# Layer-0 start-up: a second landing buffer for the key/value/gate weight units, all x tiles loaded and paced from the sync queue, and early weight splits reordered on ScalarE and VectorE

A Trainium2 kernel in raw Bass, reviewed for correctness before it was run.

## The reference

~~~python
import jax, jax.numpy as jnp
from jax import lax
import numpy as np
D_MODEL = 1024
BATCH = 1
SEQ = 1024
DEPTH = 2
DEC_BATCH = 8
DEC_SEQ = 16
PAST_LEN = 256
CHUNK = 64
HEAD_DIM = 64
D_MIX = D_MODEL
D_CONV = D_MIX // 4
CONV_WIDTH = 3
D_ATTN = D_MIX // 2
ATTN_HEADS = D_ATTN // HEAD_DIM
KV_HEADS = 2
GQA_GROUP = ATTN_HEADS // KV_HEADS
D_KV = KV_HEADS * HEAD_DIM
WINDOW = 128
WIN_CHUNKS = WINDOW // CHUNK
ROPE_DIM = HEAD_DIM // 4
ROPE_THETA = 500000.0
D_GMLP = D_MIX // 4
GMLP_HEADS = D_GMLP // HEAD_DIM
GMLP_CHUNK = 128
D_FF = 4 * D_MODEL
D_IN_PROJ = 3 * D_CONV + D_ATTN + 2 * D_KV + 2 * D_GMLP
EPS = 1e-6
kernel_name = "hymba_style_streaming_conv_swa_gmlp"
def rms_norm(x, g):
    xf = x.astype(jnp.float32)
    y = xf * lax.rsqrt(jnp.mean(xf * xf, axis=-1, keepdims=True) + EPS)
    return (y * g.astype(jnp.float32)).astype(x.dtype)
def layer_norm(x, g, b):
    xf = x.astype(jnp.float32)
    mu = jnp.mean(xf, axis=-1, keepdims=True)
    xc = xf - mu
    y = xc * lax.rsqrt(jnp.mean(xc * xc, axis=-1, keepdims=True) + EPS)
    return (y * g.astype(jnp.float32) + b.astype(jnp.float32)).astype(x.dtype)
def partial_rope(x, pos):
    half = ROPE_DIM // 2
    inv_freq = jnp.power(ROPE_THETA, -jnp.arange(half, dtype=jnp.float32) * 2.0 / ROPE_DIM)
    ang = pos.astype(jnp.float32)[:, None] * inv_freq[None, :]
    cos = jnp.cos(ang)[:, None, :].astype(x.dtype)
    sin = jnp.sin(ang)[:, None, :].astype(x.dtype)
    x1, x2, rest = x[..., :half], x[..., half:ROPE_DIM], x[..., ROPE_DIM:]
    return jnp.concatenate([x1 * cos - x2 * sin, x2 * cos + x1 * sin, rest], axis=-1)
def band_mask(q_pos, k_pos):
    qc = q_pos[..., :, None] // CHUNK
    kp = k_pos[..., None, :]
    kc = kp // CHUNK
    return (kp >= 0) & (kc <= qc) & (qc - kc < WIN_CHUNKS)
def sink_softmax(scores, mask, sinks):
    s = jnp.where(mask, scores.astype(jnp.float32), -jnp.inf)
    sink = sinks.astype(jnp.float32).reshape(KV_HEADS, GQA_GROUP)[:, :, None, None]
    m = jnp.maximum(jnp.max(s, axis=-1, keepdims=True), sink)
    e = jnp.exp(s - m)
    return e / (jnp.sum(e, axis=-1, keepdims=True) + jnp.exp(sink - m))
def attn_prompt(q, k, v, sinks):
    B, S = q.shape[:2]
    nc = S // CHUNK
    qb = q.reshape(B, nc, CHUNK, KV_HEADS, GQA_GROUP, HEAD_DIM)
    padw = ((0, 0), ((WIN_CHUNKS - 1) * CHUNK, 0), (0, 0), (0, 0))
    kp = jnp.pad(k, padw).reshape(B, nc + WIN_CHUNKS - 1, CHUNK, KV_HEADS, HEAD_DIM)
    vp = jnp.pad(v, padw).reshape(B, nc + WIN_CHUNKS - 1, CHUNK, KV_HEADS, HEAD_DIM)
    kb = jnp.concatenate([kp[:, j:j + nc] for j in range(WIN_CHUNKS)], axis=2)
    vb = jnp.concatenate([vp[:, j:j + nc] for j in range(WIN_CHUNKS)], axis=2)
    cidx = jnp.arange(nc, dtype=jnp.int32)[:, None]
    q_pos = cidx * CHUNK + jnp.arange(CHUNK, dtype=jnp.int32)[None, :]
    k_pos = (cidx - (WIN_CHUNKS - 1)) * CHUNK + jnp.arange(WIN_CHUNKS * CHUNK, dtype=jnp.int32)[None, :]
    mask = band_mask(q_pos, k_pos)[None, :, None, None]
    scores = jnp.einsum('bcqkgd,bcjkd->bckgqj', qb, kb) * (HEAD_DIM ** -0.5)
    p = sink_softmax(scores, mask, sinks)
    o = jnp.einsum('bckgqj,bcjkd->bcqkgd', p.astype(v.dtype), vb)
    return o.reshape(B, S, D_ATTN)
def attn_sample(q, k_all, v_all, q_pos, k_pos, sinks):
    B, S = q.shape[:2]
    qg = q.reshape(B, S, KV_HEADS, GQA_GROUP, HEAD_DIM)
    scores = jnp.einsum('bqkgd,bjkd->bkgqj', qg, k_all) * (HEAD_DIM ** -0.5)
    p = sink_softmax(scores, band_mask(q_pos, k_pos), sinks)
    o = jnp.einsum('bkgqj,bjkd->bqkgd', p.astype(v_all.dtype), v_all)
    return o.reshape(B, S, D_ATTN)
def short_conv(z, prev, w):
    S = z.shape[1]
    zp = jnp.concatenate([prev, z], axis=1)
    y = w[0] * zp[:, 0:S]
    for j in range(1, CONV_WIDTH):
        y = y + w[j] * zp[:, j:j + S]
    return y, zp[:, S:]
def spatial_gating(u, v_n, w_s, b_s):
    B, S = u.shape[:2]
    nc = -(-S // GMLP_CHUNK)
    vb = jnp.pad(v_n, ((0, 0), (0, nc * GMLP_CHUNK - S), (0, 0)))
    vb = vb.reshape(B, nc, GMLP_CHUNK, GMLP_HEADS, HEAD_DIM)
    blk = jnp.arange(GMLP_CHUNK, dtype=jnp.int32) // CHUNK
    w_m = jnp.where(blk[None, :] <= blk[:, None], w_s, 0)
    mixed = jnp.einsum('gij,bcjgd->bcigd', w_m, vb) + b_s.T[None, None, :, :, None]
    mixed = mixed.reshape(B, nc * GMLP_CHUNK, D_GMLP)[:, :S]
    return u * mixed
def trunk_layer(x, pos, conv_prev, kv_cache, w_norm1, w_in, w_conv, sinks, ln_g, ln_b,
                w_s, b_s, g_grp, w_out, w_norm2, w_ff1, w_ff2):
    B, S = x.shape[:2]
    h = rms_norm(x, w_norm1)
    proj = jnp.einsum('bsd,de->bse', h, w_in)
    splits = [D_CONV, 2 * D_CONV, 3 * D_CONV, 3 * D_CONV + D_ATTN, 3 * D_CONV + D_ATTN + D_KV,
              3 * D_CONV + D_ATTN + 2 * D_KV, 3 * D_CONV + D_ATTN + 2 * D_KV + D_GMLP]
    a, gc, gb, q, k, v, u, vg = jnp.split(proj, splits, axis=-1)
    z, conv_state = short_conv(gc * a, conv_prev, w_conv)
    y_conv = gb * z
    q = partial_rope(q.reshape(B, S, ATTN_HEADS, HEAD_DIM), pos)
    k = partial_rope(k.reshape(B, S, KV_HEADS, HEAD_DIM), pos)
    v = v.reshape(B, S, KV_HEADS, HEAD_DIM)
    if kv_cache is None:
        y_attn = attn_prompt(q, k, v, sinks)
    else:
        k_cache, v_cache = kv_cache
        w_buf = k_cache.shape[1]
        k_pos = jnp.concatenate([PAST_LEN - w_buf + jnp.arange(w_buf, dtype=jnp.int32), pos])
        y_attn = attn_sample(q, jnp.concatenate([k_cache, k], axis=1),
                             jnp.concatenate([v_cache, v], axis=1), pos, k_pos, sinks)
    u = jax.nn.gelu(u, approximate=False)
    vg = layer_norm(jax.nn.gelu(vg, approximate=False), ln_g, ln_b)
    y_gmlp = spatial_gating(u, vg, w_s, b_s)
    mix = jnp.concatenate([rms_norm(y_conv, g_grp[:D_CONV]),
                           rms_norm(y_attn, g_grp[D_CONV:D_CONV + D_ATTN]),
                           rms_norm(y_gmlp, g_grp[D_CONV + D_ATTN:])], axis=-1)
    x = x + jnp.einsum('bse,ed->bsd', mix, w_out)
    h2 = rms_norm(x, w_norm2)
    ff = jnp.square(jax.nn.relu(jnp.einsum('bsd,df->bsf', h2, w_ff1)))
    x = x + jnp.einsum('bsf,fd->bsd', ff, w_ff2)
    return x, conv_state, k, v, vg
def setup_inputs(seed: int = 0) -> dict:
    key = jax.random.key(seed)
    ks = jax.random.split(key, 20)
    f32 = jnp.float32
    def nrm(k, shape, s):
        return jax.random.normal(k, shape, f32) * s
    w_buf = min(WINDOW, PAST_LEN)
    return {
        "x_prompt": nrm(ks[0], (BATCH, SEQ, D_MODEL), 1.0),
        "x_sample": nrm(ks[1], (DEC_BATCH, DEC_SEQ, D_MODEL), 1.0),
        "cache_conv": nrm(ks[2], (DEPTH, DEC_BATCH, CONV_WIDTH - 1, D_CONV), 1.0),
        "cache_k": nrm(ks[3], (DEPTH, DEC_BATCH, w_buf, KV_HEADS, HEAD_DIM), 1.0),
        "cache_v": nrm(ks[4], (DEPTH, DEC_BATCH, w_buf, KV_HEADS, HEAD_DIM), 1.0),
        "w_norm1": 1.0 + nrm(ks[5], (DEPTH, D_MODEL), 0.02),
        "w_in": nrm(ks[6], (DEPTH, D_MODEL, D_IN_PROJ), D_MODEL ** -0.5),
        "w_conv": nrm(ks[7], (DEPTH, CONV_WIDTH, D_CONV), CONV_WIDTH ** -0.5),
        "attn_sinks": nrm(ks[8], (DEPTH, ATTN_HEADS), 1.0),
        "gmlp_ln_g": 1.0 + nrm(ks[9], (DEPTH, D_GMLP), 0.02),
        "gmlp_ln_b": nrm(ks[10], (DEPTH, D_GMLP), 0.02),
        "w_spatial": nrm(ks[11], (DEPTH, GMLP_HEADS, GMLP_CHUNK, GMLP_CHUNK), GMLP_CHUNK ** -0.5),
        "b_spatial": 1.0 + nrm(ks[12], (DEPTH, GMLP_HEADS, GMLP_CHUNK), 0.1),
        "w_group_norm": 1.0 + nrm(ks[13], (DEPTH, D_MIX), 0.02),
        "w_out": nrm(ks[14], (DEPTH, D_MIX, D_MODEL), D_MIX ** -0.5),
        "w_norm2": 1.0 + nrm(ks[15], (DEPTH, D_MODEL), 0.02),
        "w_ff1": nrm(ks[16], (DEPTH, D_MODEL, D_FF), D_MODEL ** -0.5),
        "w_ff2": nrm(ks[17], (DEPTH, D_FF, D_MODEL), D_FF ** -0.5),
        "w_norm_final": 1.0 + nrm(ks[18], (D_MODEL,), 0.02),
    }
def reference(x_prompt, x_sample, cache_conv, cache_k, cache_v, w_norm1, w_in, w_conv, attn_sinks,
              gmlp_ln_g, gmlp_ln_b, w_spatial, b_spatial, w_group_norm, w_out, w_norm2, w_ff1, w_ff2,
              w_norm_final):
    s_p = x_prompt.shape[1]
    s_d = x_sample.shape[1]
    pos_p = jnp.arange(s_p, dtype=jnp.int32)
    pos_d = PAST_LEN + jnp.arange(s_d, dtype=jnp.int32)
    keep = min(WINDOW, s_p)
    xp, xd = x_prompt, x_sample
    conv_p, k_p, v_p, conv_d, k_d, v_d, g_d = [], [], [], [], [], [], []
    for l in range(DEPTH):
        wl = (w_norm1[l], w_in[l], w_conv[l], attn_sinks[l], gmlp_ln_g[l], gmlp_ln_b[l],
              w_spatial[l], b_spatial[l], w_group_norm[l], w_out[l], w_norm2[l], w_ff1[l], w_ff2[l])
        zeros_prev = jnp.zeros((xp.shape[0], CONV_WIDTH - 1, D_CONV), xp.dtype)
        xp, cs, kn, vn, _ = trunk_layer(xp, pos_p, zeros_prev, None, *wl)
        conv_p.append(cs)
        k_p.append(kn[:, s_p - keep:])
        v_p.append(vn[:, s_p - keep:])
        xd, cs, kn, vn, vgn = trunk_layer(xd, pos_d, cache_conv[l], (cache_k[l], cache_v[l]), *wl)
        conv_d.append(cs)
        k_d.append(kn)
        v_d.append(vn)
        g_d.append(vgn)
    y_prompt = rms_norm(xp, w_norm_final)
    y_sample = rms_norm(xd, w_norm_final)
    return (y_prompt, y_sample, jnp.stack(conv_p), jnp.stack(k_p), jnp.stack(v_p),
            jnp.stack(conv_d), jnp.stack(k_d), jnp.stack(v_d), jnp.stack(g_d))
_drawn_inputs = setup_inputs
def setup_inputs(seed=0):
    import zlib
    import numpy as np
    out = dict(_drawn_inputs(seed))
    spreads = {}
    factors = {'attn_sinks': 6.944,
     'gmlp_ln_g': 21.339,
     'gmlp_ln_b': 20.396,
     'w_group_norm': 2.885,
     'w_norm2': 2.678,
     'w_norm_final': 24.488}
    for name, (base, spread) in spreads.items():
        noise = np.random.default_rng([zlib.crc32(name.encode()), seed]).standard_normal(out[name].shape)
        drawn = base * np.exp(spread * noise) if base else spread * noise
        out[name] = __import__('jax').numpy.asarray(drawn.astype(out[name].dtype))
    for name, factor in factors.items():
        out[name] = (out[name] * factor).astype(out[name].dtype)
    return out
~~~

## The kernel before

This version passed the check below.

Parts that the change does not touch are left out, as marked.

~~~python
from contextlib import ExitStack
import numpy as np
import concourse.bass as bass
from concourse import mybir
F32 = mybir.dt.float32
F32R = mybir.dt.float32r
ALU = mybir.AluOpType
ACT = mybir.ActivationFunctionType
AX_X = mybir.AxisListType.X
P = 128
D = 1024
SEQ = 1024
DEPTH = 2
DEC_BATCH = 8
DEC_SEQ = 16
PAST_LEN = 256
CHUNK = 64
HD = 64
HEADS = 8
G4 = 4
D_FF = 4096
ROPE = 16
ROPE_THETA = 500000.0
EPS = 1e-6
T = (SEQ + DEC_BATCH * DEC_SEQ) // P
TS = T - 1
ROWS = T * P
KD = D // P
GROUPS = 3
GW = ROWS // GROUPS
FB = 16
SC = HD ** -0.5
KEYS_S = CHUNK + DEC_SEQ
LEAD = 3
MASKED = -3.0e38
COL_CONV, COL_Q, COL_KV, COL_U, COL_END = 0, 768, 1280, 1536, 2048
LAG = (1, 4)
U_KVG, U_U, U_CONV, U_Q, U_OUT, U_FF, U_END = 0, 8, 12, 24, 32, 48, 60
UNITS = U_END
RAW = 4
CHUNKS = 2 * FB
HALF = 4
ORDER = ("P1", "P2", "P5", "P6", "P3", "P7", "P4")
FGROUPS = FB // HALF
STAGES = FGROUPS * len(ORDER)
OPS = HALF * STAGES
ROW_OPS = ("P5", "P7", "P6", "P3")
ROW_RAW = ("P1", "P2", "P4")
STORES = len(ROW_OPS) * FB
PAIRS = HALF * STAGES
SUMS = 4 * HALF * FGROUPS
CB = 3
SB = FB - CB
HR = ROWS // 2
HG = HR // 2
FORD = ("P1", "P2", "P5", "P6", "P7", "P4", "P3")
PORD = ("P1", "P2", "P5", "P7", "P6", "P4", "P3")
FOPS = len(FORD) * SB
FBANK = {"P1": 6, "P2": 2, "P5": 4, "P6": 0, "P7": 6, "P4": 2, "P3": 0}
FRAW = {"P1": 0, "P2": 1, "P5": 0, "P6": 0, "P7": 2, "P4": 1, "P3": 3}
FSUM = {"P5": 1, "P7": 2, "P6": 3, "P4": 4}
FACC = {"C11": 1, "U2": 2, "U3": 3, "C22": 4, "U4": 5, "C21": 6, "C12": 7}
class Signal:
    def __init__(self, nc, ctx, name, plan, now, by=1, primed=None):
        self.base = 0 if primed is None else 1
        self.sem = ctx.enter_context(nc.semaphore(name))
# ... lines 67 to 79 left out
    def before(self, key):
        assert self.base
        return self.sem, self.now["l"] * self.plan.get(key, self.by) + self.base
class Primed:
    def __init__(self, nc, ctx, name, primed):
        self.sem = ctx.enter_context(nc.semaphore(name))
# ... lines 86 to 88 left out
def program(nc, io, plan):
# ... lines 90 to 93 left out
    with ExitStack() as ctx:
        cursor = [16512]
        def place(name, shape, dt=F32, at=None):
# ... lines 97 to 100 left out
            return nc.alloc_sbuf_tensor_at(name, shape, dt, offset=at, align_bytes=16)
        wh = place("w_hi", [P, 8, 512], F32R)
        wl = place("w_lo", [P, 8, 512], F32R)
        raw = place("w_raw", [P, RAW, 512])
        base_n = cursor[0]
        xn = place("xn", [P, 2, D])
        gN = place("gN", [P, D])
        base_r = cursor[0]
        cursor[0] += 6144
        base_x = cursor[0]
        x = place("x", [P, T, D])
        h_all = place("h_all", [P, 2, KD, ROWS], F32R)
        hTh, hTl = h_all[:, 0], h_all[:, 1]
        base_u = cursor[0]
        q = place("q", [P, 4, ROWS], at=base_u)
        row_op = place("row_op", [P, 3, 2, 512], F32R, at=base_u + 18432)
        ygT = place("ygT", [P, 2, ROWS], at=base_u)
        kT = place("kT", [P, ROWS], at=base_u + 9216)
        v_sb = place("v_sb", [P, T, P], at=base_u + 13824)
        yc = place("yc", [P, 2, ROWS], at=base_u + 18432)
        base_c = base_u + 27648
        aT = place("aT", [P, ROWS], at=base_c)
        zT = place("zT", [P, 2 + SEQ + DEC_BATCH * (2 + DEC_SEQ)], at=base_c + 4608)
        qn = place("qn", [P, 512], at=base_c)
        qT = place("qT", [P, G4 * P], at=base_c + 2048)
        yat = place("yat", [P, G4, P], at=base_c + 4096)
        sq6 = place("sq6", [P, 6, P], at=base_c + 6144)
        cursor[0] = base_c + 9296
        S = place("S", [P, 2, HEADS * P], at=base_n)
        pT = place("pT", [P, HEADS * P], at=base_n + 8192)
        kc = place("kc", [P, 4, P], at=base_n + 2048)
        ccin = place("ccin", [16, 256], at=base_n + 4096)
        cs_out = place("cs_out", [DEC_BATCH, 2, 256], at=base_n + 5120)
        cp_out = place("cp_out", [2, 256], at=base_n + 4096)
        utmp = place("utmp", [P, 2, GW], at=base_n + 8192)
        squares = place("squares", [P, D], at=base_u + 25600)
        kn = place("kn", [P, 2, P], at=base_u + 29696)
        vn = place("vn", [P, 3, 256], at=base_u + 30720)
        wnat = place("wnat", [P, 4, P], at=base_u + 33792)
        base_h = base_u - 2 * KD * ROWS * 4
        ring_all = place("ring_all", [P, 2, KD, ROWS], F32R, at=base_h)
        b_all = place("b_all", [P, 2, KD, ROWS], at=base_h)
# ... lines 143 to 151 left out
        ring = [place("ring0", [P, HALF, 2, 512], F32R, at=base_n)[:],
                ring_all[:, :, 0:4, 0:512].rearrange("p h j n -> p j h n"),
                ring_all[:, :, 4:8, 0:512].rearrange("p h j n -> p j h n"),
                place("ring3", [P, HALF, 2, 512], F32R, at=base_u + 9216)[:]]
        y_rows = [b_all[:, h, k:k + 2, 0:512] for h in range(2) for k in range(0, KD, 2)]
        y_rows.append(xn[:, 0, :].rearrange("p (k n) -> p k n", k=2))
# ... lines 158 to 205 left out
        ps = ctx.enter_context(nc.psum_tensor("ps", [P, 8, 512], F32))
        ff_ops = nc.dram_tensor("ff_ops", [DEPTH, len(ROW_OPS), FB, P, 2, 512], F32).ap()
        ff_raw = nc.dram_tensor("ff_raw", [DEPTH, len(ROW_RAW), FB, P, 512], F32).ap()
        x_kept = nc.dram_tensor("x_kept", [DEPTH, T, P, D], F32).ap()
        ff_last = nc.dram_tensor("ff_last", [DEPTH, FB, P, 2, 2, P], F32).ap()
        now = {"l": 0}
        primed = []
        def sig(name, by=1, primed=None):
            return Signal(nc, ctx, name, plan, now, by, primed)
        def plain(name):
            return ctx.enter_context(nc.semaphore(name))
        x_in = [plain(f"x_in{t}") for t in range(T)]
        const_in = plain("const_in")
        ident_set = plain("ident_set")
        const_set = plain("const_set")
        tables_in = plain("tables_in")
        raw_in = [plain(f"raw_in{s}") for s in range(RAW)]
        w_hi_done = plain("w_hi_done")
        w_ready = Primed(nc, ctx, "w_ready", primed)
        w_used = Primed(nc, ctx, "w_used", primed)
        h1_full = plain("h1_full")
        relu_done = Primed(nc, ctx, "relu_done", primed)
        q_done = plain("q_done")
        row_sums, row_hi, row_lo = plain("row_sums"), plain("row_hi"), plain("row_lo")
        row_sent = [plain(f"row_sent{n}") for n in range(3)]
        f_in = [plain(f"f_in{n}") for n in range(4)]
        f_sum, f_hi, f_lo, f_used = plain("f_sum"), plain("f_hi"), plain("f_lo"), plain("f_used")
        f_acc, f_relu, t1_set = plain("f_acc"), plain("f_relu"), plain("t1_set")
        s_raw, s_hi, s_lo = plain("s_raw"), plain("s_hi"), plain("s_lo")
        x_saved = plain("x_saved")
        x_back = [plain(f"x_back{n}") for n in range(2)]
        raw_sent = [plain(f"raw_sent{n}") for n in range(2)]
        ring_hi, ring_lo = plain("ring_hi"), plain("ring_lo")
# ... lines 239 to 299 left out
        OUT, LAST_OUT = out_table()
# ... lines 301 to 339 left out
            return now["l"] * PAIRS + HALF * n + p + 1
        def kind_of(n):
            return ORDER[n % len(ORDER)]
        def sum_count(grp, which, j):
            return now["l"] * SUMS + (grp * 4 + which) * HALF + j + 1
        def pair_bank(n, p):
            return (6, 7, 4, 5, 0, 1)[(HALF * n + p) % 6]
        def final_order(layers):
            return (0, 1, 2, 3, 8, 4, 5, 6, 7) if layers == DEPTH else tuple(range(T))
        def slot_free(i, l):
            j = i - 8
            return l * (j + 1 + U_END) if j < 0 else l * UNITS + j + 1
        def raw_landed(n):
            attn = [u for u in range(U_OUT, U_OUT + 16) if (u - U_OUT) // 4 % 2]
            halves = len([u for u in attn if u <= n and u % RAW == n % RAW])
            return 16 * (now["l"] * (UNITS // RAW + 8 // RAW) + n // RAW + 1 + halves)
        def released(i):
            return w_used.count(now["l"] * UNITS + (i + 1))
        def early_splits(l, t):
            return ({1: (4, 5, 6, 7)} if l == 0 else {1: (0,), 2: (1,), 3: (2, 3), 4: (4, 5, 6, 7)}).get(t, ())
        def norm_banks(w, t):
            first = (0, 2)[t % 2] if w == 1 else (6, 4)[t % 2]
            return first, first + 1
        def gain_of(i):
            if not U_OUT <= i < U_OUT + 16:
                return None
            part, j = (i - U_OUT) // 4 % 2, (i - U_OUT) % 4
            k = 2 + j if part else (0, 1, 6, 7)[j]
            return gcT[:, k:k + 1]
        def ids_of_w1(b):
            return U_FF + 4 * b
        def load_x(engine, tiles):
            for t in tiles:
                src = x_prompt[0, tile(t), :] if t < TS else x_sample.rearrange("b s d -> (b s) d")
                engine.dma_start(x[:, t, :], src).then_inc(x_in[t], 16)
        @block.sync
        def _(sp):
            load_x(sp, (0,))
            sp.dma_start(gN[:], w_norm1[0:1, :].broadcast_to([P, D])).then_inc(*g1_in.tick(None))
            in_rows = w_in.rearrange("l d e -> (l d) e")
            out_rows = w_out.rearrange("l d e -> (l d) e")
            in_k = w_in.rearrange("l (k p) e -> (l k) p e", p=P)
            ff1_k = w_ff1.rearrange("l (k p) e -> (l k) p e", p=P)
            def load(dst, src, signal, key=None):
                sp.dma_start(dst, src, allow_slow_non_contiguous=True).then_inc(*signal.tick(key))
            def gate_tables():
                l = now["l"]
                load(lng[:], ln_g[bass.ds(l, 1), :].broadcast_to([P, 256]), gate_in)
                load(lnb[:], ln_b[bass.ds(l, 1), :].broadcast_to([P, 256]), gate_in)
                for g in range(4):
                    load(bspT[64 * (g % 2):64 * (g % 2) + 64, g // 2, :],
                         b_spatial[l, g:g + 1, :].broadcast_to([64, P]), gate_in, "last")
                load(wnat[:], w_spatial[l].rearrange("g i j -> i g j"), gate_in, "wnat")
            def unit(n, shift, dst, src):
                l, s = now["l"], n % RAW
                if isinstance(shift, int) and n < RAW:
                    sp.wait_ge(*w_ready.count(l * (UNITS + n - RAW + 1)))
                else:
                    sp.wait_ge(*w_ready.count(l * UNITS + shift + (n - RAW + 1)))
                sp.dma_start(dst, src).then_inc(raw_in[s], 16)
            def rows_unit(n, shift, rows, r0, c0, cols):
                s = n % RAW
                unit(n, shift, raw[:, s, 0:cols], rows[bass.ds(r0, P), c0:c0 + cols])
# ... lines 403 to 427 left out
            def rows_stored(grp):
# ... lines 429 to 433 left out
                sp.wait_ge(last_sent, 16 * (now["l"] * FB + HALF * (grp + 1)))
            def load_w2(dst, name, grp, half, col):
                f0 = grp * HALF * 2 * P
                rows = w_ff2[now["l"], f0:f0 + HALF * 2 * P, col:col + 512].rearrange("(j h p) e -> h p j e", h=2, p=P)
                sp.dma_start(dst, rows[half]).then_inc(b_in[name], 16)
            def load_ring(n):
                grp = n // len(ORDER)
                if n >= 4:
                    sp.wait_ge(pair_done, pair_count(n - 4, HALF - 1))
                if kind_of(n) in ROW_RAW:
                    src = ff_raw[now["l"], ROW_RAW.index(kind_of(n)), grp * HALF:(grp + 1) * HALF]
                    sp.dma_start(ring[n % 4][:, :, 1, :].bitcast(F32), src.rearrange("j p n -> p j n")).then_inc(
                        ring_in[n % 4], 16)
                    return
                src = ff_ops[now["l"], ROW_OPS.index(kind_of(n)), grp * HALF:(grp + 1) * HALF]
                for h in range(2):
                    sp.dma_start(ring[n % 4][:, :, h, :].bitcast(F32),
                                 src[:, :, h, :].rearrange("j p n -> p j n")).then_inc(ring_in[n % 4], 16)
            def f_units(b):
                if b == CB:
                    sp.wait_ge(*w_ready.count((now["l"] + 1) * UNITS))
                else:
                    sp.wait_ge(f_lo, fop(b - 1, len(FORD) - 1))
                for j in range(4):
                    c, hk = divmod(j, 2)
                    k0, c0 = now["l"] * KD + 4 * hk, (2 * b + c) * P
                    sp.dma_start(raw[:, j, :].rearrange("p (k e) -> p k e", k=4),
                                 ff1_k[bass.ds(k0, 4), :, bass.ds(c0, P)].rearrange("k p e -> p k e")).then_inc(
                                     f_in[j], 16)
            def keep_x(t):
                sp.wait_ge(*out_acc.at((1, t, 1)))
                sp.dma_start(x_kept[now["l"], t], x[:, t, :]).then_inc(x_saved, 16)
            def bring_x(part):
                tiles = (slice(0, HALF), slice(HALF, T))[part]
                sp.dma_start(x[:, tiles, :], x_kept[now["l"], tiles].rearrange("t p d -> p t d")).then_inc(
                    x_back[part], 16)
            def load_last(grp):
                src = ff_last[now["l"], grp * HALF:(grp + 1) * HALF]
                sp.dma_start(ring_all[:, 0, 4:8, HR:HR + 512].bitcast(F32),
                             src.rearrange("j p h c n -> p j (h c n)")).then_inc(last_landed, 16)
            for l in range(DEPTH):
                now["l"] = l
                for k in range(KD):
                    if l == 0 and k == RAW:
                        load_x(sp, (2,))
                    unit(U_KVG + k, 0, raw[:, k % RAW, :].rearrange("p (a e) -> p a e", a=2),
                         in_rows[bass.ds(l * D + k * P, P), COL_KV:COL_END].rearrange("p (a e) -> p a e", e=256)[:, 0:3:2, :])
                if l == 0:
                    gate_tables()
                sp.wait_ge(*ws_done.at("act"))
                sp.nop(nofuse=True)
                sp.wait_ge(*ws_zero.at(None))
                sp.nop(nofuse=True)
                for b in range(DEC_BATCH):
                    load(wsS[16 * b:16 * b + 16, :, 16 * b:16 * b + 16], wsT[0:16, :, 0:16], diag_in, "last")
                for c in range(2):
                    for hk in range(2):
                        cols_unit(U_U + 2 * c + hk, 0, in_k, l * KD + 4 * hk, COL_U + c * P)
                for cb in range(6):
                    if cb == 0:
                        sp.wait_ge(*norm_T.at((1, TS)))
                        sp.nop(nofuse=True)
                        load(ccin[:], cache_conv[l].rearrange("b j c -> (b j) c"), mid_in)
                        for b in range(DEC_BATCH):
# ... lines 498 to 502 left out
                for k in range(KD):
                    rows_unit(U_Q + k, 0, in_rows, l * D + k * P, COL_Q, 512)
                sp.wait_ge(*mixed_full.at(TS))
                sp.nop(nofuse=True)
# ... lines 507 to 510 left out
                for n in range(2):
                    for part in range(2):
                        for j in range(4):
                            i = U_OUT + 8 * n + 4 * part + j
                            cols = slice(n * 512, n * 512 + 512)
                            s = i % RAW
                            if part == 1:
                                r0 = l * D + 256 + HD * j
                                unit(i, 0, raw[0:HD, s, :], out_rows[bass.ds(r0, HD), cols])
                                sp.dma_start(raw[HD:P, s, :], out_rows[bass.ds(r0 + HD * G4, HD), cols]).then_inc(
                                    raw_in[s], 16)
                            else:
# ... lines 523 to 588 left out
            for k, t in enumerate(final_order(DEPTH)):
                dst = y_prompt[0, tile(t), :] if t < TS else y_sample.rearrange("b s d -> (b s) d")
                sp.wait_ge(fin_y, k + 1)
                sp.dma_start(dst.rearrange("p (k n) -> p k n", k=2), y_rows[k]).then_inc(fin_out, 16)
            sp.wait_ge(fin_out, 16 * T)
        @block.gpsimd
        def _(pool):
# ... lines 596 to 603 left out
            def here():
                pool.nop(nofuse=True)
            def load(dst, src, signal, key=None):
                pool.dma_start(dst, src, allow_slow_non_contiguous=True).then_inc(*signal.tick(key))
            def powers():
                for t in range(T):
# ... lines 610 to 616 left out
            def next_power(layers, k):
                t = final_order(layers)[k]
                pool.wait_ge(next_ss, layers * T + k + 1)
                here()
                nc.gpsimd.tensor_scalar(ms[:, t:t + 1], ss[:, t:t + 1], 1.0 / D, EPS, ALU.mult,
# ... lines 622 to 634 left out
            for l in range(DEPTH):
# ... lines 636 to 653 left out
                for c in range(2):
                    load(wcT[:, c, :], w_conv[l, :, c * P:(c + 1) * P].rearrange("j p -> p j"),
                         layer_in)
                    load(gcT[:, c:c + 1], w_group[bass.ds(l, 1), c * P:(c + 1) * P].rearrange("l p -> p l"), layer_in)
                    load(gcT[:, 6 + c:7 + c], w_group[bass.ds(l, 1), 768 + c * P:768 + (c + 1) * P].rearrange("l p -> p l"),
                         layer_in)
                for g in range(2):
                    load(gcT[64 * g:64 * g + 64, 2:6],
                         w_group[bass.ds(l, 1), 256 + 256 * g:512 + 256 * g].rearrange("l (h d) -> d (l h)", d=HD),
                         layer_in)
                load(sink[:, 0, :], sinks[bass.ds(l, 1), :].broadcast_to([P, HEADS]), layer_in)
                for b in range(DEC_BATCH):
                    load(sink1[16 * b:16 * b + 16, :],
                         sinks[bass.ds(l, 1), b:b + 1].broadcast_to([16, 1]), layer_in, "last")
                pool.wait_ge(*zst_out.at(1))
                here()
# ... lines 670 to 676 left out
                here()
                load(gN[:], w_norm2[bass.ds(l, 1), :].broadcast_to([P, D]), g2_in)
                powers()
                if l == DEPTH - 1:
                    pool.wait_ge(pair_done, pair_count(STAGES - 4, HALF - 1))
                    pool.dma_start(gN[:], w_final.rearrange("(a d) -> a d", a=1).broadcast_to([P, D])).then_inc(fin_in, 16)
                if l == DEPTH - 1:
                    for k in range(T):
                        next_power(DEPTH, k)
            pool.wait_ge(*conv_sent.at("last"))
            pool.wait_ge(*outs.at("last"))
        @block.scalar
        def _(act):
            def split(ids, cols=512):
                for i in ids:
                    l, n = now["l"], i
                    act.wait_ge(raw_in[n % RAW], raw_landed(n))
                    act.wait_ge(*w_used.count(slot_free(i, l)))
                    if l > 0 and i < 8:
                        act.wait_ge(pair_done, l * PAIRS - (HALF if i < 4 else 0))
                    gain = gain_of(i)
                    if gain is None:
                        nc.scalar.activation(wh[:, i % 8, 0:cols], raw[:, n % RAW, 0:cols],
                                             ACT.Copy).then_inc(w_hi_done, 1)
                    else:
                        act.wait_ge(*layer_in.at("last"))
                        nc.scalar.activation(wh[:, i % 8, :], raw[:, n % RAW, :], ACT.Copy,
                                             scale=gain).then_inc(w_hi_done, 1)
            def norm_sum(t):
                act.wait_ge(*out_acc.at((1, t, 1)))
                act.wait_ge(*(norm_ss.at(t - 1) if t >= 1 else pv_full.at(TS)))
                nc.scalar.activation(squares[:], x[:, t, :], ACT.Square,
                                     accum_out=ss[:, t:t + 1]).then_inc(*norm_ss.tick(t))
            def next_sum(layers, t):
                k = final_order(layers).index(t)
                if layers == 0:
                    act.wait_ge(x_in[t], 16)
                elif t < HALF:
# ... lines 715 to 718 left out
                else:
                    act.wait_ge(e_added, layers * 2 * FGROUPS)
                if layers > 0 or k >= 1:
                    act.wait_ge(next_ss, layers * T + k)
                nc.scalar.activation(squares[:], x[:, t, :], ACT.Square,
                                     accum_out=ss[:, t:t + 1]).then_inc(next_ss, 1)
            def norm_high(w, t):
                for h, bank in enumerate(norm_banks(w, t)):
# ... lines 727 to 763 left out
            def rows_high(b, ks):
                l = now["l"]
                parts = row_parts(b)
                for k in ks:
                    o, name = row_number(b, k), ROW_OPS[k]
                    act.wait_ge(row_sent[o % 3], 16 * (o // 3))
                    act.wait_ge(row_sums, (l * FB + b) * 4 + {"P5": 1, "P7": 2, "P6": 3, "P3": 4}.get(name, 0))
                    act.wait_ge(q_done, l * CHUNKS + 2 * b + 2)
                    nc.scalar.activation(row_op[:, o % 3, 0, :], parts[name], ACT.Copy).then_inc(row_hi, 1)
            def last_high(b):
                act.wait_ge(last_sent, 16 * (now["l"] * FB + b))
                act.wait_ge(q_done, now["l"] * CHUNKS + 2 * b + 2)
                first = (2 * b) % 4
                nc.scalar.activation(last_op[:, 0], q[:, first:first + 2, SEQ:], ACT.Copy).then_inc(last_hi, 1)
            def op_high(n):
                half, kind, grp, l = n % 2, kind_of(n), n // len(ORDER), now["l"]
# ... lines 780 to 786 left out
                for j in range(HALF):
                    if kind in ("P1", "P2", "P3"):
                        act.wait_ge(b_in[{"P1": "b11", "P2": "b21", "P3": "b22"}[kind]], 16 * (l * FGROUPS + grp + 1))
                    else:
                        act.wait_ge(t_made, sum_count(grp, ("P5", "P6", "P7", "P4").index(kind), j))
                    nc.scalar.activation(wh[:, HALF * half + j, :], w[:, j, :], ACT.Copy).then_inc(op_hi, 1)
            def z_high(grp, js):
                act.wait_ge(b_in["b12"], 16 * (now["l"] * FGROUPS + grp + 1))
# ... lines 795 to 798 left out
            def f_high(b, kind):
# ... lines 800 to 809 left out
                else:
                    act.wait_ge(f_in[FRAW[kind]], 16 * (fblock(b) + 1))
                nc.scalar.activation(wh[:, fslot(b, i), :], raw[:, FRAW[kind], :], ACT.Copy).then_inc(f_hi, 1)
            def s_high(which, pair):
                act.wait_ge(s_raw, now["l"] * 8 + 2 * which + pair + 1)
# ... lines 815 to 831 left out
                    act.wait_ge(*ring_landed(n))
                    for j in range(HALF):
                        nc.scalar.activation(ring[n % 4][:, j, 0, :], ring[n % 4][:, j, 1, :].bitcast(F32),
                                             ACT.Copy).then_inc(ring_hi, 1)
            def copy_part(n, p):
                grp = n // len(ORDER)
                if n == 0:
                    act.wait_ge(*raw_rows_sent(FB - 2))
                    act.wait_ge(row_lo, row_count(FB - 2, len(ROW_OPS) - 1))
                    act.wait_ge(last_lo, now["l"] * FB + FB - 1)
                act.wait_ge(pair_done, pair_count(n, p))
                if grp > 0:
                    act.wait_ge(x_added, pair_count(n - 2, p))
                nc.scalar.activation(part[p][:], ps[:, pair_bank(n, p), :], ACT.Copy).then_inc(part_set, 1)
            now["l"] = 0
            load_x(act, (1,))
            act.wait_ge(const_set, 1)
            nc.scalar.activation(es[:], ones[:], ACT.Gelu).then_inc(tables_in, 1)
            next_sum(0, 0)
            load_x(act, range(3, T))
            split((0, 1))
            next_sum(0, 1)
            split((2, 3))
            def conv_bank(cb, g):
                return ps[:, (0, 4)[cb % 2] + g, 0:GW]
            def key_rows(t):
                act.wait_ge(*(kvg_full.at(t) if t < TS else released(U_KVG + 7)))
                if t >= 2:
                    act.wait_ge(*kT_full.at(t - 2))
                bank = ps[:, 4 + t % 2, :]
                nc.scalar.activation(kn[:, t % 2, :], bank[:, 0:P], ACT.Copy).then_inc(*kn_raw.tick(t))
                nc.scalar.activation(v_sb[:, t, :], bank[:, P:2 * P], ACT.Copy).then_inc(*v_done.tick(t))
            def gate_rows(t):
                if t >= 3:
                    act.wait_ge(*mixed_full.at(t - 3))
                nc.scalar.activation(vn[:, t % 3, :], ps[:, 4 + t % 2, 256:512], ACT.Gelu).then_inc(*vg_done.tick(t))
            def keys_turned(t):
                act.wait_ge(*kT_full.at(t))
# ... lines 870 to 876 left out
            def u_gelu(c, g):
                n = GROUPS * c + g
                act.wait_ge(*(u_full.at((c, g)) if g < GROUPS - 1 else released(U_U + 2 * c + 1)))
                if n == 0:
                    act.wait_ge(*xn_ready.at((1, TS)))
                if n >= 2:
                    act.wait_ge(*ygT_done.at(divmod(n - 2, GROUPS)))
                nc.scalar.activation(utmp[:, n % 2, :], ps[:, 4 * c + g, 0:GW], ACT.Gelu).then_inc(*u_raw.tick((c, g)))
            for l in range(DEPTH):
                now["l"] = l
                ahead = 2 if l == 0 else HALF
                if l > 0:
                    act.wait_ge(op_lo, l * OPS)
                    act.wait_ge(pair_done, l * PAIRS - HALF)
                for t in range(T + LAG[l]):
                    split(early_splits(l, t))
                    if t < T:
                        norm_high(1, t)
                    if t + ahead < T:
                        next_sum(l, t + ahead)
                    i = t - LAG[l]
                    if i == TS:
                        split(range(U_U, U_U + 4))
                    if i >= 0:
                        key_rows(i)
                        gate_rows(i)
                    if i == 0:
                        mixers()
                    if i >= 1:
                        keys_turned(i - 1)
                split(range(U_CONV, U_CONV + 4))
                keys_turned(TS)
                for g in range(GROUPS):
                    u_gelu(0, g)
# ... lines 911 to 952 left out
                def copy_qT(t):
# ... lines 954 to 957 left out
                    if t < TS:
                        nc.scalar.activation(qT[:], src, ACT.Copy).then_inc(*qT_done.tick(t))
                    else:
                        sv = src.rearrange("p (h b q) -> p b h q", h=G4, b=DEC_BATCH)
# ... lines 962 to 1115 left out
                if l + 1 < DEPTH:
                    for t in range(HALF):
                        next_sum(l + 1, t)
                else:
                    for t in final_order(DEPTH):
                        next_sum(DEPTH, t)
        @block.vector
        def _(dve):
            steps = [0]
            def link(ins):
                steps[0] += 1
                ins.then_inc(dve_step, 1)
                dve.wait_ge(dve_step, steps[0])
            V = nc.vector
            def lo_unit(n, slot, count, cols, gain):
                dve.wait_ge(w_hi_done, count)
                if gain is None:
                    V.tensor_tensor(wl[:, slot, 0:cols], raw[:, n % RAW, 0:cols], wh[:, slot, 0:cols].bitcast(F32),
                                    ALU.subtract).then_inc(w_ready.sem, 1)
                else:
                    V.scalar_tensor_tensor(wl[:, slot, :], raw[:, n % RAW, :], gain, wh[:, slot, :].bitcast(F32),
                                           ALU.mult, ALU.subtract).then_inc(w_ready.sem, 1)
            def split(ids, cols=512):
                for i in ids:
                    lo_unit(i, i % 8, now["l"] * UNITS + i + 1, cols, gain_of(i))
            def normalise(w, t):
                if w == 1:
                    dve.wait_ge(next_r, now["l"] * T + t + 1)
                    dve.wait_ge(*(norm_T.at((1, t - 2)) if t >= 2 else norm_T.before((2, TS))))
                else:
                    dve.wait_ge(*norm_r.at(t))
                dve.wait_ge(*(g1_in if w == 1 else g2_in).at(None))
                V.scalar_tensor_tensor(xn[:, t % 2, :], x[:, t, :], rs[:, t:t + 1], gN[:], ALU.mult,
                                       ALU.mult).then_inc(*xn_ready.tick((w, t)))
            def norm_low(w, t):
                for h, bank in enumerate(norm_banks(w, t)):
                    dve.wait_ge(*norm_hi.at((w, t, h)))
                    V.tensor_tensor(hTl[:, 4 * h:4 * h + 4, tile(t)],
                                    ps[:, bank, :].rearrange("p (k n) -> p k n", k=4),
                                    hTh[:, 4 * h:4 * h + 4, tile(t)].bitcast(F32),
                                    ALU.subtract).then_inc(*norm_lo.tick((w, t, h)))
            def rotate(src, heads, t, done):
                v = src.rearrange("p (h d) -> p h d", d=HD)
                c = cosb[:, t, :].unsqueeze(1).broadcast_to([P, heads, ROPE])
                s0 = sinb[:, t, 0:8].unsqueeze(1).broadcast_to([P, heads, 8])
# ... lines 1161 to 1474 left out
            for l in range(DEPTH):
# ... lines 1476 to 1496 left out
                        ins = V.tensor_tensor(ygT[:, :, tile(t)].rearrange("p c (b q) -> p c b q", b=DEC_BATCH),
                                              ps[:, 7, 0:256].rearrange("p (c b q) -> p c b q", c=2, b=DEC_BATCH),
                                              bspT[:, :, 0:DEC_SEQ].unsqueeze(2).broadcast_to([P, 2, DEC_BATCH, DEC_SEQ]),
                                              ALU.add)
                    ins.then_inc(*mixed_out.tick(t))
                def u_gate(c, g):
                    cols = slice(g * GW, (g + 1) * GW)
                    dve.wait_ge(*u_raw.at((c, g)))
                    dve.wait_ge(*mixed_out.at(3 * g + 2))
                    V.tensor_tensor(ygT[:, c, cols], utmp[:, (GROUPS * c + g) % 2, :], ygT[:, c, cols],
                                    ALU.mult).then_inc(*ygT_done.tick((c, g)))
                if l == 0:
                    normalise(1, 0)
                    split((0, 1))
                for t in range(T + LAG[l]):
                    if t + 1 < T:
                        normalise(1, t + 1)
                    if l > 0 and t < HALF:
                        now["l"] = l - 1
                        add_pair(STAGES - 1, t)
                        now["l"] = l
                    if l == 0 and t == 0:
                        split((2, 3))
                    split(early_splits(l, t))
                    if t < T:
                        norm_low(1, t)
                    if t == 0:
                        V.memset(wsT[64:128, :, 0:64], 0.0)
                        V.memset(wsS[:], 0.0).then_inc(*ws_zero.tick())
                    i = t - LAG[l]
                    if i >= 1:
                        gate_norm(i - 1)
                    if i >= 3:
                        mix_out(i - 3)
                    if i == TS:
                        split(range(U_U, U_U + 4))
                    if i >= 0:
                        if i == 0:
                            dve.wait_ge(const_in, 32)
                        dve.wait_ge(*kn_raw.at(i))
                        rotate(kn[:, i % 2, :], 2, i, k_rot)
                        gate_moments(i)
# ... lines 1539 to 1771 left out
        def _(pe):
            def product(out, sh, sl, mh, ml, first, last):
                pe.matmul(out, sh, mh, start=first, stop=False)
                pe.matmul(out, sh, ml, start=False, stop=False)
                return pe.matmul(out, sl, mh, start=False, stop=last)
            def unit_ready(i):
                pe.wait_ge(*w_ready.count(now["l"] * UNITS + i + 1))
            def rows_by_cols(out, t, first_id, ks, cols=512, sum_of=None, at=None):
                sum_of = sum_of or ks
                for n, k in enumerate(ks):
# ... lines 1782 to 1790 left out
            def cols_by_rows(out, g, first_id, ks=range(KD)):
                for k in ks:
                    i = first_id + k // 4
                    if g == 0 and k % 4 == 0:
                        pe.wait_ge(*w_ready.count(now["l"] * UNITS + i + 1))
                    w0 = (k % 4) * P
                    ins = product(out, wh[:, i % 8, w0:w0 + P], wl[:, i % 8, w0:w0 + P],
# ... lines 1798 to 2215 left out
_INS = ["x_prompt", "x_sample", "cache_conv", "cache_k", "cache_v", "w_norm1", "w_in", "w_conv", "attn_sinks",
        "gmlp_ln_g", "gmlp_ln_b", "w_spatial", "b_spatial", "w_group_norm", "w_out", "w_norm2", "w_ff1", "w_ff2",
        "w_norm_final"]
_KV = (2, HD)
_OUTS = [(1, SEQ, D), (DEC_BATCH, DEC_SEQ, D), (DEPTH, 1, 2, 256), (DEPTH, 1, P) + _KV, (DEPTH, 1, P) + _KV,
         (DEPTH, DEC_BATCH, 2, 256), (DEPTH, DEC_BATCH, DEC_SEQ) + _KV, (DEPTH, DEC_BATCH, DEC_SEQ) + _KV,
         (DEPTH, DEC_BATCH, DEC_SEQ, 256)]
def rotary_tables():
    half = ROPE // 2
    inv = (np.float32(ROPE_THETA) ** (-np.arange(half, dtype=np.float32) * np.float32(2.0 / ROPE))).astype(np.float32)
    pos = np.concatenate([np.arange(SEQ), np.tile(PAST_LEN + np.arange(DEC_SEQ), DEC_BATCH)]).astype(np.float32)
# ... lines 2227 to 2230 left out
def kernel(**inputs):
# ... lines 2232 to 2236 left out
    for _ in range(2):
        plan["all"] = []
        nc = _bacc.Bacc("TRN2", target_bir_lowering=False, num_devices=1)
        args = [nc.dram_tensor(name, a.shape, mybir.dt.from_np(a.dtype), kind="ExternalInput").ap()
                for name, a in arrays.items()]
        args += [nc.dram_tensor(f"out_{i}", shape, F32, kind="ExternalOutput").ap() for i, shape in enumerate(_OUTS)]
# ... lines 2243 to 2248 left out
~~~

## The change

The change speeds up the start of layer 0. Weight units 4 to 7 land in a new buffer, `raw_first`, laid over the still idle `ygT` space, so their DMAs need not wait for the four `raw` slots to be split. All x tiles now come from the sync queue, tile 1 between weight units and tiles 3 to 8 paced by `next_ss`, which leaves early DMA time to the weights. On ScalarE and VectorE the early splits move behind the first tiles' norm work, so the transposed activations are ready sooner.

~~~diff
--- before.py
+++ after.py
@@ -114,8 +114,9 @@
         base_u = cursor[0]
         q = place("q", [P, 4, ROWS], at=base_u)
         row_op = place("row_op", [P, 3, 2, 512], F32R, at=base_u + 18432)
         ygT = place("ygT", [P, 2, ROWS], at=base_u)
+        raw_first = place("raw_first", [P, RAW, 512], at=base_u)
         kT = place("kT", [P, ROWS], at=base_u + 9216)
         v_sb = place("v_sb", [P, T, P], at=base_u + 13824)
         yc = place("yc", [P, 2, ROWS], at=base_u + 18432)
         base_c = base_u + 27648
@@ -219,8 +220,9 @@
         ident_set = plain("ident_set")
         const_set = plain("const_set")
         tables_in = plain("tables_in")
         raw_in = [plain(f"raw_in{s}") for s in range(RAW)]
+        first_in = [plain(f"first_in{s}") for s in range(RAW)]
         w_hi_done = plain("w_hi_done")
         w_ready = Primed(nc, ctx, "w_ready", primed)
         w_used = Primed(nc, ctx, "w_used", primed)
         h1_full = plain("h1_full")
@@ -351,13 +353,18 @@
             return l * (j + 1 + U_END) if j < 0 else l * UNITS + j + 1
         def raw_landed(n):
             attn = [u for u in range(U_OUT, U_OUT + 16) if (u - U_OUT) // 4 % 2]
             halves = len([u for u in attn if u <= n and u % RAW == n % RAW])
-            return 16 * (now["l"] * (UNITS // RAW + 8 // RAW) + n // RAW + 1 + halves)
+            aside = 1 if now["l"] > 0 or n >= 2 * RAW else 0
+            return 16 * (now["l"] * (UNITS // RAW + 8 // RAW) + n // RAW + 1 + halves - aside)
+        def is_first(n):
+            return now["l"] == 0 and RAW <= n < 2 * RAW
+        def raw_of(n):
+            return raw_first[:, n % RAW, :] if is_first(n) else raw[:, n % RAW, :]
         def released(i):
             return w_used.count(now["l"] * UNITS + (i + 1))
         def early_splits(l, t):
-            return ({1: (4, 5, 6, 7)} if l == 0 else {1: (0,), 2: (1,), 3: (2, 3), 4: (4, 5, 6, 7)}).get(t, ())
+            return ({0: (2, 3, 4, 5), 1: (6, 7)} if l == 0 else {1: (0,), 2: (1,), 3: (2, 3), 4: (4, 5, 6, 7)}).get(t, ())
         def norm_banks(w, t):
             first = (0, 2)[t % 2] if w == 1 else (6, 4)[t % 2]
             return first, first + 1
         def gain_of(i):
@@ -473,14 +480,23 @@
                              src.rearrange("j p h c n -> p j (h c n)")).then_inc(last_landed, 16)
             for l in range(DEPTH):
                 now["l"] = l
                 for k in range(KD):
-                    if l == 0 and k == RAW:
-                        load_x(sp, (2,))
-                    unit(U_KVG + k, 0, raw[:, k % RAW, :].rearrange("p (a e) -> p a e", a=2),
-                         in_rows[bass.ds(l * D + k * P, P), COL_KV:COL_END].rearrange("p (a e) -> p a e", e=256)[:, 0:3:2, :])
+                    if l == 0 and k == 2:
+                        load_x(sp, (1,))
+                    src = in_rows[bass.ds(l * D + k * P, P), COL_KV:COL_END].rearrange("p (a e) -> p a e", e=256)[:, 0:3:2, :]
+                    dst = raw_of(U_KVG + k).rearrange("p (a e) -> p a e", a=2)
+                    if is_first(U_KVG + k):
+                        sp.dma_start(dst, src).then_inc(first_in[k % RAW], 16)
+                    else:
+                        unit(U_KVG + k, 0, dst, src)
                 if l == 0:
-                    gate_tables()
+                    load_x(sp, (2,))
+                    for t in range(3, T):
+                        sp.wait_ge(next_ss, t - 2)
+                        load_x(sp, (t,))
+                        if t == 3:
+                            gate_tables()
                 sp.wait_ge(*ws_done.at("act"))
                 sp.nop(nofuse=True)
                 sp.wait_ge(*ws_zero.at(None))
                 sp.nop(nofuse=True)
@@ -689,15 +705,18 @@
         def _(act):
             def split(ids, cols=512):
                 for i in ids:
                     l, n = now["l"], i
-                    act.wait_ge(raw_in[n % RAW], raw_landed(n))
+                    if is_first(n):
+                        act.wait_ge(first_in[n % RAW], 16)
+                    else:
+                        act.wait_ge(raw_in[n % RAW], raw_landed(n))
                     act.wait_ge(*w_used.count(slot_free(i, l)))
                     if l > 0 and i < 8:
                         act.wait_ge(pair_done, l * PAIRS - (HALF if i < 4 else 0))
                     gain = gain_of(i)
                     if gain is None:
-                        nc.scalar.activation(wh[:, i % 8, 0:cols], raw[:, n % RAW, 0:cols],
+                        nc.scalar.activation(wh[:, i % 8, 0:cols], raw_of(n)[:, 0:cols],
                                              ACT.Copy).then_inc(w_hi_done, 1)
                     else:
                         act.wait_ge(*layer_in.at("last"))
                         nc.scalar.activation(wh[:, i % 8, :], raw[:, n % RAW, :], ACT.Copy,
@@ -843,16 +862,13 @@
                 if grp > 0:
                     act.wait_ge(x_added, pair_count(n - 2, p))
                 nc.scalar.activation(part[p][:], ps[:, pair_bank(n, p), :], ACT.Copy).then_inc(part_set, 1)
             now["l"] = 0
-            load_x(act, (1,))
             act.wait_ge(const_set, 1)
             nc.scalar.activation(es[:], ones[:], ACT.Gelu).then_inc(tables_in, 1)
             next_sum(0, 0)
-            load_x(act, range(3, T))
             split((0, 1))
             next_sum(0, 1)
-            split((2, 3))
             def conv_bank(cb, g):
                 return ps[:, (0, 4)[cb % 2] + g, 0:GW]
             def key_rows(t):
                 act.wait_ge(*(kvg_full.at(t) if t < TS else released(U_KVG + 7)))
@@ -888,12 +904,17 @@
                 if l > 0:
                     act.wait_ge(op_lo, l * OPS)
                     act.wait_ge(pair_done, l * PAIRS - HALF)
                 for t in range(T + LAG[l]):
-                    split(early_splits(l, t))
+                    if l > 0:
+                        split(early_splits(l, t))
                     if t < T:
                         norm_high(1, t)
-                    if t + ahead < T:
+                    if l == 0 and t == 1:
+                        next_sum(l, ahead)
+                    if l == 0:
+                        split(early_splits(l, t))
+                    if t + ahead < T and (l > 0 or t > 0):
                         next_sum(l, t + ahead)
                     i = t - LAG[l]
                     if i == TS:
                         split(range(U_U, U_U + 4))
@@ -1129,9 +1150,9 @@
             V = nc.vector
             def lo_unit(n, slot, count, cols, gain):
                 dve.wait_ge(w_hi_done, count)
                 if gain is None:
-                    V.tensor_tensor(wl[:, slot, 0:cols], raw[:, n % RAW, 0:cols], wh[:, slot, 0:cols].bitcast(F32),
+                    V.tensor_tensor(wl[:, slot, 0:cols], raw_of(n)[:, 0:cols], wh[:, slot, 0:cols].bitcast(F32),
                                     ALU.subtract).then_inc(w_ready.sem, 1)
                 else:
                     V.scalar_tensor_tensor(wl[:, slot, :], raw[:, n % RAW, :], gain, wh[:, slot, :].bitcast(F32),
                                            ALU.mult, ALU.subtract).then_inc(w_ready.sem, 1)
@@ -1508,19 +1529,23 @@
                 if l == 0:
                     normalise(1, 0)
                     split((0, 1))
                 for t in range(T + LAG[l]):
-                    if t + 1 < T:
+                    first = l == 0 and t == 1
+                    if t + 1 < T and not first:
                         normalise(1, t + 1)
                     if l > 0 and t < HALF:
                         now["l"] = l - 1
                         add_pair(STAGES - 1, t)
                         now["l"] = l
-                    if l == 0 and t == 0:
-                        split((2, 3))
-                    split(early_splits(l, t))
+                    if l > 0:
+                        split(early_splits(l, t))
                     if t < T:
                         norm_low(1, t)
+                    if l == 0:
+                        split(early_splits(l, t))
+                    if first:
+                        normalise(1, t + 1)
                     if t == 0:
                         V.memset(wsT[64:128, :, 0:64], 0.0)
                         V.memset(wsS[:], 0.0).then_inc(*ws_zero.tick())
                     i = t - LAG[l]
~~~

## The check

The check is the build for the chip, then a run in the instruction-level simulator with its race detector on. The run must end, and the outputs must be finite and agree with the reference within bounds. The ways it can end:

A. it passes
B. a data race: two accesses to the same memory (SBUF, PSUM or DRAM) that nothing orders, a PSUM bank conflict among them
C. a semaphore race: a wait that different increments can meet, or an increment or clear that is not ordered with a wait and can change what the wait sees
D. deadlock or hang: instructions wait on each other for ever, whether the build finds the cycle, the simulator stops, or the run times out
E. NaN or inf turns up in an output or on the way
F. wrong values: finite, but they differ from the reference by more than the check allows
G. a read of memory that was never written or still holds another tile's data, or an access out of bounds
H. the build refuses the kernel: no space, an operand or instruction that the hardware rules do not allow, or a check of the builder such as low-precision accumulation
I. the chip stops the program with an error

## The review, before the run

**`raw_first` space.** It holds 4·512·4 = 8192 bytes at `base_u`. `ygT` covers 9216 bytes there, and `q` starts at the same place. `kT` starts at +9216, `v_sb` at +13824, `squares` at +25600 and `kn` at +29696, so among the placements shown only `ygT` and `q` overlap it. The first `ygT` write is `mix_out(0)` on VectorE at t = 4. The last `raw_first` read is `lo_unit` of unit 7 at t = 1.
- ScalarE's reads are ordered before VectorE's by `dve.wait_ge(w_hi_done, count)`.
- Unit 7's `w_ready` gates the key/value product, which feeds the mixing that `mix_out(0)` drains.
- The DMA writes reach the readers through `act.wait_ge(first_in[n % RAW], 16)`. Each of these semaphores gets one increment of 16 in the whole program.

**`raw_in` counts.** Per slot a layer used to give 15 + 2 = 17 landings; layer 0 now gives 16.
- Layer 0, n = 0: 16·1, correct.
- n = 8: 16·(2+1−1) = 32, which is units 0 and 8.
- Layer 1, n = 0: 16·(17+1−1) = 16·17, which is 16 landings plus one.
- Layer 1, n = 4: 16·18.

`aside` is zero only for n = 0 to 3 of layer 0, because units 4 to 7 take the `first_in` branch. All counts match.

**Reuse of `raw`.** Unit 8 waits for `w_ready` 5, although slot 0 last held unit 0. That is stricter than needed and cannot cycle, since unit 4 waits for nothing on SP. Layer 1 takes the old path, because `is_first` tests `now["l"] == 0`. `raw_of` is used consistently by the DMA, the high copy and the low subtraction.

**x loading.** SP waits `next_ss >= t - 2` before tile t, so tile 8 needs `next_sum(0, 5)`. ScalarE runs that at t = 3, and it needs tile 5, which waits only for count 3. Tile 1 is issued at k = 2, before any `next_ss` wait. `gate_tables()` follows tile 3 and so needs only count 1; `mixers()` at t = 1 gets `wnat` in time. The later SP work (diagonal blocks, `U_U` units) is needed only around the last tile, long after count 6.

**Order of sums.** ScalarE runs sums 0, 1, then 2 and 3 at t = 1, then 4 onward to 8 at t = 6. None is skipped or doubled: t = 0 is excluded by `(l > 0 or t > 0)`. The order matches `final_order(0)` and the wait on `layers * T + k`.

**VectorE against ScalarE.** VectorE runs `normalise` 0, low 0–1, `normalise` 1, `norm_low` 0, low 2–5, the memsets, `norm_low` 1, low 6–7, `normalise` 2. ScalarE runs high 0–1, `norm_high` 0, high 2–5, `norm_high` 1, sum 2, high 6–7, sum 3. Every VectorE wait meets an earlier ScalarE item. `xn_ready`, `norm_lo` and `w_hi_done` keep their sequence. The memsets still precede low 7, so orderings obtained through the first key/value product remain.

**Least trusted place.** High 6–7 now follow `norm_high(1, 1)`, which needs TensorE's transpose of tile 1. If TensorE issued the product of tile 0, which needs unit 7, before that transpose, the engines would wait in a ring. That code is not shown. `LAG[0] = 1`, the early `normalise(1, t + 1)`, and `key_rows(i)` placed after `norm_high(1, t)` all indicate that TensorE transposes tile t before multiplying tile t − 1. In that order there is no ring.

**Remaining points.** Four more semaphores are allocated. The Trainium skill's overview page gives 256 per NeuronCore, of which some are reserved, and the visible ones number about fifty, so the hidden ones would have to be many. PSUM banks and their waits are untouched. Arithmetic is identical, every read column of `raw_first` is written, and the dtype matches `raw`. Hidden placements at `base_u` that are live at start-up are possible but unlikely.

Chances: A 0.86, B 0.04, C 0.01, D 0.05, E 0.005, F 0.01, G 0.01, H 0.01, I 0.005.

Forecast: A

## The result

The version passed the check. It also gave the right result on a Trainium2 chip.

## Which parts matter

Each of these was run through the same check:

- the change without its part at lines 477 to 693 (from `if l == 0 and k == RAW:`) of the kernel before: deadlocked ("DeadlockException: Deadlock detected! / simulate(): machine quiescent with 21 timeline(s) still parked — deadlock: /   core 0 I-11966: parked on DeviceAcquire { device: Engine { engine: PE, component: WAIT_STAGE }, role: OTHER, parts: DeviceParts { mask: 65535, mode: 0 } }")

## Why

The version passed with the race detector on and ran right on the chip. The lines below are why the riskiest places hold; except where a run is named, the slips mentioned were not run.

**The new buffer.** `raw_first` takes 8192 bytes at `base_u`, inside `ygT` (9216 bytes) and the start of `q`.
- `early_splits` puts the last read of unit 7 on VectorE in trip t = 1.
- The first `ygT` write visible is `mix_out(i - 3)`, reached first at t = 4, because `LAG[0]` is 1 and `i` must be 3. It is on the same engine and later in the code; what orders it after that read is that unit 7's `w_ready` gates the key/value product, which feeds the mixing that `mix_out(0)` drains.
- ScalarE's reads come before VectorE's through `dve.wait_ge(w_hi_done, count)`.
- A buffer longer than 9216 bytes would also reach `kT`, which starts at +9216.

**Landing.** Each `first_in[s]` receives one increment of 16 in the program, and `split` waits for 16. All three users go through `raw_of`: the DMA, the high copy and the low subtraction. `is_first` also tests `now["l"] == 0`, so layer 1 returns to `raw`.

**Shifted counts.** Units 4 to 7 no longer raise `raw_in` in layer 0, so each slot gets 16 landings there instead of 17.
- `aside` makes unit 8 wait for 32 (units 0 and 8) and layer 1's unit 0 for 16·17.
- Without `aside`, unit 8 would wait for 48. On ScalarE that wait stands before unit 8's high copy, while the third landing on slot 0 is unit 12. On SP, if it is loaded with shift 0, unit 12 comes after a wait for `w_ready` 9, which needs unit 8's low part. The two would wait for each other.
- With `aside` set for units 0 to 3, the wait would be for 0, and `raw` could be read before its data arrived.

**Pacing of x.** SP issues tile t after `sp.wait_ge(next_ss, t - 2)`, that is after the sum of tile t − 3. ScalarE's sum of tile t waits for `x_in[t]` and for count t. The load therefore asks only for earlier sums. A wait for `t + 1` would ask for the sum of the very tile SP had not yet loaded. Tile 1 is sent at `k == 2`, before any such wait.

**Engine order.** ScalarE and VectorE both take splits 2 to 5 after tile 0's norm work and 6 to 7 after tile 1's. `w_hi_done` is therefore raised in the order VectorE counts it. `next_sum` still runs 0, 1, 2, 3 onward: t = 1 makes sums 2 and 3, and t = 0 makes none.

**The run with a part left out.** Lines 477 to 693 cover the SP loads and the `first_in` wait in `split`. Without them the kernel deadlocked.
- By the code, ScalarE's `next_sum(0, 1)` stands after `split((0, 1))` and before the trip loop, and it waits for `x_in[1]`.
- The old holder, `load_x(act, (1,))` at the head of ScalarE's queue, is deleted by another part of the change. SP's restored code loads only tiles 0 and 2, so nothing ever raises `x_in[1]`.
- The tool message names only a parked PE, so this cause is read from the code. The run shows that the parts depend on each other. It tests neither the overlap nor `aside`.

**Not settled by code shown.** TensorE's order of the tile 1 transpose and the tile 0 product is not printed. The pass shows that it closes no ring.

## On a chip

A simulator pass leaves open how DMA completions interleave on silicon. Here `first_in` has one transfer per semaphore and waits for the full 16, which by the Trainium skill's page on DMA bandwidth and descriptors is the count that means all data landed; the chip run then gave the right result.

## The review in hindsight

The forecast was right. The step that decided it was counting with real numbers what moving four loads to another semaphore does to `raw_in`: "n = 8: 16·(2+1−1) = 32, which is units 0 and 8", and layer 1's unit 0 at 16·17. The step "Tile 1 is issued at k = 2, before any `next_ss` wait" was equally useful: the left-out run deadlocked once that load had no replacement, as the code explains it.

The place it trusted least, splits 6 to 7 behind `norm_high(1, 1)`, was closed by inference from `LAG[0] = 1` and the order of `key_rows(i)`, and it said so. The pass bears the conclusion out.

The reuse of `raw_first` was argued through unit 7's `w_ready` and TensorE's key/value product, a semaphore chain whose TensorE part is not printed. The review also placed the last read and the first `ygT` write in VectorE's code, at t = 1 and t = 4.

## What to carry to other kernels

When some loads move to a new buffer and semaphore, recount every later wait on the old semaphore, across layers as well, because each wait counts all earlier landings. When a load moves from one engine's queue to another, check that each waited-for semaphore still has an issuer: here the deletions without the new sync-queue loads deadlocked. When loads are paced by progress of their consumer, check that each load asks only for work that does not need that load.
